# A change to a kernel

A Trainium2 kernel in Tile. Each change is traced through the code before it is run; then its result is given, and at the end why.

## The inputs

From the reference program:

~~~python
D_MODEL = 1024
BATCH = 1
SEQ = 256
DEPTH = 2
MLA_HEADS = 16
MLA_Q_RANK = 384
MLA_KV_RANK = 256
MLA_NOPE = 64
MLA_ROPE = 32
MLA_QK = MLA_NOPE + MLA_ROPE
MLA_V = 64
ROPE_THETA = 10000.0
Q_BLOCK = 128
GLA_HEADS = 4
GLA_DK = D_MODEL // 2 // GLA_HEADS
GLA_DV = D_MODEL // GLA_HEADS
GLA_GATE_RANK = 16
GLA_TAU = 16.0
GLA_CHUNK = 64
PEER_HEADS = 8
PEER_NKEYS = 128
PEER_EXPERTS = PEER_NKEYS * PEER_NKEYS
PEER_QDIM = 128
PEER_HALF = PEER_QDIM // 2
PEER_TOPK = 16
PEER_BLOCK = 128
NORM_EPS = 1e-6
N_MLA = (DEPTH + 1) // 2
N_GLA = DEPTH // 2
DEPTH_2 = 1
CHUNK = 64
D_CONV = 1024
CONV_WIDTH = 3
HEAD_DIM = 64
N_HEADS = 16
D_ATT = N_HEADS * HEAD_DIM
N_GROUPS = 4
EXPERTS_PER_GROUP = 8
N_EXPERTS = N_GROUPS * EXPERTS_PER_GROUP
TOP_K = 2
D_EXPERT = 512
MOE_BLOCK = 256
EPS = 1e-6
SPLITS = (D_CONV, D_CONV, D_CONV, D_ATT, D_ATT, D_ATT, N_HEADS, D_MODEL, D_MODEL)
D_IN_PROJ = sum(SPLITS)
_drawn_inputs = setup_inputs
def setup_inputs(seed=0):
    out = dict(first_inputs(seed))
    for name, value in second_inputs(seed + 1).items():
        if name != "x":
            out[name + "_2"] = value
    return out
def setup_inputs(seed=0):
    import zlib
    import numpy as np
    out = dict(_drawn_inputs(seed))
    spreads = {}
    factors = {'gla_b_g': 3.02, 'conv_b_2': 4.092, 'norm_final_g_2': 2.881}
    for name, (base, spread) in spreads.items():
        noise = np.random.default_rng([zlib.crc32(name.encode()), seed]).standard_normal(out[name].shape)
        drawn = base * np.exp(spread * noise) if base else spread * noise
        out[name] = __import__('jax').numpy.asarray(drawn.astype(out[name].dtype))
    for name, factor in factors.items():
        out[name] = (out[name] * factor).astype(out[name].dtype)
    return out
~~~

## The kernel

This version passes the check below. Parts that the changes do not touch are left out, as marked.

~~~python
import itertools
import math
from contextlib import ExitStack, contextmanager
import numpy as np
import concourse.bass as bass
import concourse.tile as tile
from concourse import mybir
FT = mybir.dt.float32
FR = mybir.dt.float32r
BF = mybir.dt.bfloat16
I32 = mybir.dt.int32
U32 = mybir.dt.uint32
AF = mybir.ActivationFunctionType
OP = mybir.AluOpType
AX = mybir.AxisListType
PSUM = bass.MemoryType.PSUM
NEG = -1.0e30
COLS = {}
def _col(name, n):
    COLS[name] = (sum(v[1] for v in COLS.values()), n)
for _n, _k in (("qk_g", 2), ("b_g", 4), ("g_on", 2), ("conv_w", 24), ("conv_b", 8), ("b_forget", 1), ("fin", 8)):
    _col(_n, _k)
NCOLS = sum(v[1] for v in COLS.values())
def _chunks(v):
    return np.ascontiguousarray(v.reshape(-1, 128).T)
def _pack_units(u):
    n = u.shape[0]
    if n % 2:
        u = np.concatenate([u, np.zeros((1,) + u.shape[1:], u.dtype)])
    u = u.reshape(-1, 2, 128, 512).transpose(0, 2, 1, 3)
    return np.ascontiguousarray(u).reshape(-1, 128, 1024)
def pack_tok(w):
    k, n = w.shape
    u = w.reshape(k // 128, 128, n // 512, 512).transpose(2, 0, 1, 3)
    return _pack_units(u.reshape(-1, 128, 512))
def pack_T(w):
    k, n = w.shape
    a = w.reshape(k // 128, 128, n // 128, 128).transpose(2, 1, 0, 3)
    return np.ascontiguousarray(a).reshape(n // 128, 128, k)
def pack_inputs(I):
# ... lines 41 to 44 left out
    def put(name, a):
        s, n = COLS[name]
        cols[:a.shape[0], s:s + n] = a
# ... lines 48 to 54 left out
    put("b_forget", np.tile(I["b_forget_2"], 6).reshape(96, 1))
    o["cols"] = cols
    o["rows"] = np.ascontiguousarray(np.stack([I["attn_norm_g"][0], I["ffn_norm_g"][0], I["attn_norm_g"][1],
                                               I["ffn_norm_g"][1], I["norm_mix_g_2"], I["norm_ffn_g_2"]]))
    o["qn"] = np.concatenate([gq[64:], gk[64:]])
# ... lines 60 to 85 left out
    o["mx_f"] = np.ascontiguousarray(np.tile(f, (1, 1, 6))).reshape(128, 768)
# ... lines 87 to 96 left out
class InOrder:
    def __init__(self, tc, engine):
        self.tc, self.engine, self.last = tc, engine, None
    def __getattr__(self, name):
        f = getattr(self.engine, name)
        def g(*a, **k):
            r = f(*a, **k)
            if self.last is not None:
                self.tc.add_manual_dep(r.ins, self.last, mybir.DependencyInfo(
                    mybir.DependencyClass.NoSync, mybir.DependencyReason.DATA), reason="in order")
            self.last = r.ins.name
            return r
        return g
class K:
    def __init__(self, tc, ins, es):
        self.tc, self.nc, self.i = tc, tc.nc, ins
        nc = self.nc
        self.cp = es.enter_context(tc.tile_pool(name="cp", bufs=1))
        self.pp = es.enter_context(tc.tile_pool(name="pp", bufs=1))
        cp = self.cp
        self.h = self.pp.tile([128, 2, 1024], FT, name="h", tag="h")
        self.cols = cp.tile([128, NCOLS], FT, name="cols")
        self.iota = cp.tile([128, 128], FT, name="iota")
        nc.gpsimd.iota(self.iota, pattern=[[1, 128]], base=0, channel_multiplier=0,
                       allow_small_or_imprecise_dtypes=True)
        self.diag = cp.tile([128, 128], FT, name="diag")
        nc.gpsimd.iota(self.diag, pattern=[[1, 128]], base=0, channel_multiplier=-1,
                       allow_small_or_imprecise_dtypes=True)
        self.mhalf = cp.tile([128, 1], FT, name="mhalf")
        nc.gpsimd.memset(self.mhalf, -0.5)
        self.ident = cp.tile([128, 128], FT, name="ident")
        nc.vector.tensor_scalar(self.ident, self.diag, 0.0, None, op0=OP.is_equal)
        self.flip = 0
        self.ssq = {}
        self.psum = es.enter_context(tc.tile_pool(name="banks", bufs=1, space=PSUM, reuse_waits="tile"))
        self.ahead = []
        self.NQ, self.NG, self.LEAD, self.LATE, self.BG = 2, 10, 13, 36, 1.0
        self.xb = {}
        self.MP, self.G1, self.G2, self.G3, self.G4, self.BK = 34, 0, 4, 2, 1, 3
        self.CP, self.QS, self.KS = 0, 1, 0
        self.gate = None
        self.junk = None
        self.WN, self.W0, self.WL = 5, 12, 4
        self.W1, self.W2 = 20, 13
        self.NRAW, self.NHL, self.NHL1 = 4, 12, 12
    def iotas(self):
        self.iota4 = self.rp.tile([128, 128, 4], BF, name="iota4")
        self.nc.vector.tensor_copy(self.iota4, self.iota[:, :, None].to_broadcast([128, 128, 4]))
    def consts(self):
        self.nc.sync.dma_start(self.cols, self.i["cols"])
    def col(self, name, j=0, p=128):
        s, n = COLS[name]
        return self.cols[:p, s + j:s + j + 1]
    def ps(self, tag="ps"):
        tag = tag if tag in self.banks else ("tp" if tag == "ps" else "ps")
        k = self.banks[tag].pop(0)
        self.banks[tag].append(k)
        return self.bank(k)
    def bank(self, k):
        return self.psum.tile([128, 512], FT, name="ps", tag=f"bank{k}", bufs=1)
    def keep_h(self):
        self.h = self.pp.tile([128, 2, 1024], FT, name="h", tag="h")
        for b in range(2):
            for n in range(2):
                self.nc.gpsimd.tensor_copy(self.h[:, b, n * 512:n * 512 + 1], self.x[1][:, 7, 255:256].bitcast(FT))
                self.copy(self.h[:, b, n * 512:(n + 1) * 512], self.y[b][n])
    def residual(self, banks):
        out = []
        for b, k in banks:
            p = self.bank(k)
            n = len(out) % 2
            self.nc.tensor.matmul(p, self.ident, self.h[:, b, n * 512:(n + 1) * 512], start=True, stop=False,
                                  skip_group_check=True)
            out.append(p)
        return out
    def acc(self):
        return self.ps("acc" if "acc" in self.banks else "ps")
    def rings(self, name):
        return self.tc.tile_pool(name=name, bufs=1, reuse_waits="tile")
    def experts_pool(self):
        return self.tc.tile_pool(name="we", bufs=1, reuse_waits="tile")
    def run(self, out):
        with self.rings("ld") as self.lp:
            with self.rings("r0") as self.rp:
                self.iotas()
                self.mla()
                self.experts()
            with self.experts_pool() as self.wp:
                with self.rings("r1") as self.rp:
                    self.NHL = self.NHL1
                    self.mixer()
                self.moe(out)
    @contextmanager
    def phase(self, name, **banks):
        self.banks = {k: list(v) for k, v in banks.items()}
        with self.tc.tile_pool(name=name, bufs=1, reuse_waits="tile") as mp:
            yield mp
    def raw(self, name="raw"):
        return self.lp.tile([128, 1024], FT, name=name, tag="raw", bufs=self.NRAW)
    def load(self, src, n=1024):
        t = self.raw()
        if self.gate is not None:
            self.nc.gpsimd.tensor_copy(t[:96, 0:1], self.gate)
        self.nc.sync.dma_start(t[:, :n], src)
        return t
    def copy(self, out, src):
        self.flip ^= 1
        if self.flip:
            self.nc.scalar.activation(out, src, AF.Copy)
        else:
            self.nc.vector.tensor_copy(out, src)
    def split(self, src, n=512, pool=False):
        nc = self.nc
        H = self.rp.tile([128, 512], FR, name="wh", tag="hl", bufs=self.NHL)
        L = self.rp.tile([128, 512], FR, name="wl", tag="hl", bufs=self.NHL)
        nc.scalar.activation(H[:, :n], src, AF.Copy)
        e = nc.gpsimd if pool else nc.vector
        e.tensor_tensor(L[:, :n], src, H[:, :n].bitcast(FT), op=OP.subtract)
        return H, L
    def split_to(self, H, L, src, scale=None):
        nc = self.nc
        if scale is None:
            nc.scalar.activation(H, src, AF.Copy)
            nc.vector.tensor_tensor(L, src, H.bitcast(FT), op=OP.subtract)
        else:
            nc.scalar.activation(H, src, AF.Copy, scale=scale)
            nc.vector.scalar_tensor_tensor(L, src, scale, H.bitcast(FT), op0=OP.mult, op1=OP.subtract)
    def units(self, src, pool=False):
        for t in range(src.shape[0]):
            r = self.load(src[t])
            for u in range(2):
                yield self.split(r[:, u * 512:(u + 1) * 512], pool=pool)
    def mm3(self, out, aH, aL, bH, bL, start, stop, **kw):
        mm = self.nc.tensor.matmul
        mm(out, aH, bH, start=start, stop=False, **kw)
        mm(out, aL, bH, start=False, stop=False, **kw)
        mm(out, aH, bL, start=False, stop=stop, **kw)
    def rstd1(self, out, ss, n):
        nc = self.nc
        nc.vector.tensor_scalar(out, ss, 1.0 / n, 1e-6, op0=OP.mult, op1=OP.add)
        nc.gpsimd.tensor_tensor(out, out, self.mhalf, op=OP.pow)
    def square(self, b, n, src):
        if n == 0:
            self.ssq[b] = self.pp.tile([128, 4], FT, name="st", tag="st", bufs=4)
        j = self.junk = self.pp.tile([128, 512], BF, name="junk", tag="junk")
        self.nc.scalar.activation(j, src, AF.Square, scale=1.0 / 32, accum_out=self.ssq[b][:, n:n + 1])
    def load_gain(self, k, tile=None):
        a = self.i["rows"]
        self.grow = self.raw("grow") if tile is None else tile
        self.nc.sync.dma_start(self.grow, bass.AP(tensor=a.tensor, offset=a.offset + k * 1024, ap=[[0, 128], [1, 1024]]))
    def normed(self, b, xn=None, src=None):
        nc = self.nc
        xn = self.raw("xn") if xn is None else xn
        src = src or self.y[b]
        if b not in self.ssq:
            for n in range(2):
                self.square(b, n, src[n])
        st = self.ssq.pop(b)
        nc.vector.tensor_scalar(st[:, 2:3], st[:, 0:1], st[:, 1:2], 1e-6, op0=OP.add, op1=OP.add)
        nc.gpsimd.tensor_tensor(st[:, 3:4], st[:, 2:3], self.mhalf, op=OP.pow)
        for n in range(2):
            s = slice(n * 512, (n + 1) * 512)
            nc.vector.scalar_tensor_tensor(xn[:, s], src[n], st[:, 3:4], self.grow[:, s], op0=OP.mult, op1=OP.mult)
        return xn
    def warm(self, p, src, n, lhs=None):
        if lhs is None:
            lhs = self.iota4.rearrange("p a b -> p (a b)")[:, 0:128] if src.dtype == BF else self.ident
        out = p[:lhs.shape[-1], :int(np.prod(src.shape[1:]))]
        if len(src.shape) == 3:
            out = out.rearrange("p (a b) -> p a b", a=src.shape[1])
        for _ in range(n):
            self.nc.tensor.matmul(out, lhs, src, start=True, stop=True, skip_group_check=True)
    def x_tile(self, b, name="x"):
        t = self.lp.tile([128, 2, 8, 128], FR, name=name, tag=("xH", "xL")[b])
        return t[:, 0], t[:, 1]
    def norm_b(self, b, xn=None, tags=("ps", "ps"), warm=0):
        xn = self.normed(b, xn)
        self.xb[b] = self.x_tile(b)
        self.tok_T(xn, None, *self.xb[b], None, tags, warm)
    def norm_T(self, tags, src=None, bufs=(None, None), first=False):
        xH = self.lp.tile([128, 8, 256], FR, name="xH", tag="xH")
        xL = self.lp.tile([128, 8, 256], FR, name="xL", tag="xL")
        for b in range(2):
            xn = self.normed(b, bufs[b], src and src[b])
            self.tok_T(xn, b, xH, xL, None, tags[b], self.WN if b and not first else 0)
        self.x = xH, xL
    def proj_tok(self, xH, xL, nk, src, n, evac, it=None, gain=None):
        it = it or self.units(src)
        for j in range(n // 512):
# ... lines 286 to 289 left out
            for c in range(nk):
                if last and c == nk - 4:
                    self.load_gain(*gain)
                kept.append((c, next(it)))
                if last and nk - 4 <= c < nk - 1:
                    continue
                for b in range(2):
                    s = slice(b * 128, (b + 1) * 128)
                    for k, (wH, wL) in kept:
                        self.mm3(ps[b], xH[:, k, s], xL[:, k, s], wH, wL, k == 0 and not add, k == nk - 1,
# ... lines 300 to 303 left out
    def proj_T(self, xH, xL, src, n, evac, it=None):
        it = it or self.units(src)
        for j in range(n // 128):
            p = self.ps()
            for c in range(8):
                if c % 4 == 0:
                    wH, wL = next(it)
                s = slice((c % 4) * 128, (c % 4 + 1) * 128)
                self.mm3(p[:, :256], wH[:, s], wL[:, s], xH[:, c, :], xL[:, c, :], c == 0, c == 7)
            evac(j, p[:, :256])
    def sums(self, j, b, p):
        self.square(b, j, p)
    def causal(self, pool):
        nc = self.nc
        m = pool.tile([128, 384], BF, name="cmask")
        nc.vector.tensor_scalar(m[:, 0:128], self.diag, 0.0, NEG, op0=OP.is_gt, op1=OP.mult)
        nc.vector.memset(m[:, 128:256], 0.0)
        nc.vector.tensor_copy(m[:, 256:384], m[:, 0:128])
        return m
    def attention(self, pool, mask, scores, v, scale, oH, oL, qs=None, between=None, lent=None):
        nc = self.nc
        parts = ((0, slice(0, 128)), (1, slice(128, 384)))
        probs = {}
        lent = lent or [pool.tile([128, 4, 384], FT, name=n) for n in ("sm", "pr")]
        def front(hp):
            for hd in (2 * hp, 2 * hp + 1):
# ... lines 330 to 332 left out
                mx = pool.tile([128, 10], FT, name="mx", bufs=6)
# ... lines 334 to 350 left out
        def back(hp):
            po = self.ps("po")
            for e in range(2):
# ... lines 354 to 356 left out
                for k in range(3):
                    nc.tensor.transpose(pt[:, k * 128:(k + 1) * 128], pr[:, k * 128:(k + 1) * 128], self.ident)
                pT = pool.tile([128, 384], FT, name="pT", bufs=3)
                self.copy(pT, pt[:, :384])
                o = po[e * 64:(e + 1) * 64, :]
                nc.tensor.matmul(o[:, 0:256], v(0, hd), pT[:, 0:256], start=True, stop=False, skip_group_check=True)
                nc.tensor.matmul(o[:, 128:256], v(1, hd), pT[:, 256:384], start=False, stop=True,
                                 skip_group_check=True)
            self.split_to(oH[:, hp, :], oL[:, hp, :], po[:, :256])
# ... lines 366 to 372 left out
    def mla(self):
        nc, tc = self.nc, self.tc
        with self.phase("mla", acc=(0, 1), tp=(2, 3), sc=(4, 5), po=(6, 7)) as mp:
            nb = mp.tile([128, 3, 1024], FT, name="nb", tag="sq")
            nb = [nb[:, k, :] for k in range(3)]
            nc.sync.dma_start(self.h[:, 0, :], self.i["x"][0])
            self.load_gain(0, nb[2])
            nc.sync.dma_start(self.h[:, 1, :], self.i["x"][1])
            self.warm(self.ps("po"), self.iota4.rearrange("p a b -> p (a b)"), self.W0)
            self.norm_T((("tp", "tp"), ("po", "po")),
                        [[self.h[:, b, n * 512:(n + 1) * 512] for n in range(2)] for b in range(2)], nb, first=True)
            def row(name, n):
                t = mp.tile([128, n], FT, name=name)
                a = self.i[name]
                nc.sync.dma_start(t, bass.AP(tensor=a.tensor, offset=a.offset, ap=[[0, 128], [1, n]]))
                return t
            xH, xL = self.x
            acc = [[self.ps("acc"), self.ps("acc")], [self.ps("sc"), self.ps("sc")]]
            cuts = (slice(0, 384), slice(384, 672))
            kept = []
            for c in range(8):
                if c == 2:
                    self.consts()
                    qn, lg = row("qn", 64).rearrange("p (k h d) -> p k h d", k=2, h=2), row("lat_g", 640)
                    posi = mp.tile([128, 2], I32, name="posi")
                    nc.sync.dma_start(posi, self.i["pos"])
                r = self.load(self.i["w_down"][c], 672)
                kept.append((c, [self.split(r[:, w], w.stop - w.start) for w in cuts]))
                if c == 6:
                    continue
                for b in range(2):
                    s = slice(b * 128, (b + 1) * 128)
                    for k, parts in kept:
                        for i, w in enumerate(cuts):
# ... lines 407 to 410 left out
            posf = mp.tile([128, 2], FT, name="posf")
            nc.vector.tensor_copy(posf, posi)
            inv = mp.tile([128, 16], FT, name="inv")
            fr = np.float32(10000.0) ** (-np.arange(16, dtype=np.float32) / np.float32(16))
            for k in range(16):
                nc.gpsimd.memset(inv[:, k:k + 1], float(fr[k]))
            ang = mp.tile([128, 2, 16], FT, name="ang")
            for b in range(2):
                nc.vector.tensor_scalar(ang[:, b, :], inv, posf[:, b:b + 1], None, op0=OP.mult)
            tr = mp.tile([128, 2, 16], FT, name="tr")
            tu = mp.tile([128, 2, 16], FT, name="tu")
# ... lines 422 to 437 left out
            tabs = mp.tile([128, 2, 2, 2, 2, 16], FT, name="tabs")
            for f, src in enumerate((tu, ang)):
                for k in range(2):
                    nc.gpsimd.tensor_tensor(tabs[:, k, f], qn[:, k, :, None, :].to_broadcast([128, 2, 2, 16]),
                                            src[:, None, :, :].to_broadcast([128, 2, 2, 16]), op=OP.mult)
            def rope(x, k, nh):
                shp = [128, 2, nh, 16]
                tab = lambda f, half: tabs[:, k, f, half, :, None, :].to_broadcast(shp)
                tt = [mp.tile([128, 2, 8, 16], FT, name=f"t{i}", bufs=2)[:, :, :nh, :] for i in range(4)]
                lo, hi = x[:, :, :, 0:16], x[:, :, :, 16:32]
                nc.vector.tensor_tensor(tt[0], lo, tab(0, 0), op=OP.mult)
                nc.vector.tensor_tensor(tt[1], hi, tab(1, 1), op=OP.mult)
                nc.gpsimd.tensor_tensor(tt[2], hi, tab(0, 1), op=OP.mult)
                nc.gpsimd.tensor_tensor(tt[3], lo, tab(1, 0), op=OP.mult)
                nc.vector.tensor_tensor(lo, tt[0], tt[1], op=OP.subtract)
                nc.vector.tensor_tensor(hi, tt[2], tt[3], op=OP.add)
            st = mp.tile([128, 2, 5], FT, name="lst")
            junk = mp.tile([128, 384], BF, name="junk")
            lat = mp.tile([128, 2, 640], FT, name="lat")
            kr = mp.tile([128, 2, 1, 32], FT, name="kr")
            qlH = mp.tile([128, 3, 256], FR, name="qlH")
            qlL = mp.tile([128, 3, 256], FR, name="qlL")
            klH = mp.tile([128, 2, 256], FR, name="klH")
            klL = mp.tile([128, 2, 256], FR, name="klL")
            for b in range(2):
# ... lines 463 to 465 left out
                nc.vector.tensor_scalar(st[:, b, 2:4], st[:, b, 0:2], 1e-6, None, op0=OP.add)
                nc.gpsimd.tensor_tensor(st[:, b, 2:4], st[:, b, 2:4], self.mhalf.to_broadcast([128, 2]), op=OP.pow)
                nc.vector.scalar_tensor_tensor(lat[:, b, 384:640], a1, st[:, b, 3:4], lg[:, 384:640], op0=OP.mult,
                                               op1=OP.mult)
                nc.vector.scalar_tensor_tensor(lat[:, b, 0:384], a0, st[:, b, 2:3], lg[:, 0:384], op0=OP.mult,
                                               op1=OP.mult)
                s = slice(b * 128, (b + 1) * 128)
                for n, o, H, L in ((2, 384, klH, klL), (3, 0, qlH, qlL)):
                    p = self.ps()
                    if n == 2:
                        self.warm(p, junk, self.WL)
                    for c in range(n):
                        nc.tensor.transpose(p[:, c * 128:(c + 1) * 128], lat[:, b, o + c * 128:o + (c + 1) * 128],
                                            self.ident)
                    self.split_to(H[:, :, s], L[:, :, s], p[:, :n * 128].rearrange("p (c t) -> p c t", c=n))
# ... lines 481 to 485 left out
            q = mp.tile([128, 2, 16, 96], FT, name="q")
            k = mp.tile([128, 2, 16, 96], FT, name="k")
            v = mp.tile([128, 2, 1024], FT, name="v")
            sq = mp.tile([128, 3072], FT, name="sq", tag="sq")
# ... lines 490 to 492 left out
            ss = mp.tile([128, 2, 16], FT, name="ss")
            rk = mp.tile([128, 2, 16], FT, name="rk")
            rq = mp.tile([128, 2, 16], FT, name="rq")
            half = lambda n: self.mhalf[:, :, None].to_broadcast([128, 2, n])
            def kv_proj(t, ev, tag, pool):
                r = self.load(self.i["w_ukv"][t])
                ws = [self.split(r[:, c * 512:(c + 1) * 512], pool=pool) for c in range(2)]
                for b in range(2):
                    p = self.ps(tag)
                    s = slice(b * 128, (b + 1) * 128)
                    for c in range(2):
                        self.mm3(p, klH[:, c, s], klL[:, c, s], *ws[c], c == 0, c == 1)
                    ev(b, p)
            def k_proj(g, tag, pool):
                hs = slice(8 * g, 8 * g + 8)
                def ev(b, p):
                    p = p.rearrange("p (h d) -> p h d", d=64)
                    nc.scalar.activation(sqk[:, b], p, AF.Square, scale=96.0 ** -0.5)
                    nc.scalar.activation(k[:, b, hs, 0:64], p, AF.Copy)
                kv_proj(g, ev, tag, pool)
                step = 4 if self.KS >> g & 1 else 8
                for h0 in range(0, 8, step):
                    hs = slice(8 * g + h0, 8 * g + h0 + step)
                    nc.vector.tensor_reduce(ss[:, :, hs], sqk[:, :, h0:h0 + step, :], axis=AX.X, op=OP.add)
                    nc.vector.scalar_tensor_tensor(ss[:, :, hs], ss[:, :, hs], 1e-6,
                                                   st[:, :, 4:5].to_broadcast([128, 2, step]), op0=OP.add, op1=OP.add)
                    nc.gpsimd.tensor_tensor(rk[:, :, hs], ss[:, :, hs], half(step), op=OP.pow)
                    for b in range(2):
                        r = rk[:, b, hs, None]
                        nc.vector.tensor_tensor(k[:, b, hs, 0:64], k[:, b, hs, 0:64], r.to_broadcast([128, step, 64]),
                                                op=OP.mult)
                        nc.gpsimd.tensor_tensor(k[:, b, hs, 64:96], kr[:, b].to_broadcast([128, step, 32]),
                                                r.to_broadcast([128, step, 32]), op=OP.mult)
            def v_proj(g, tag, pool):
                kv_proj(2 + g, lambda b, p: self.copy(v[:, b, g * 512:(g + 1) * 512], p), tag, pool)
            def q_proj(g, pc, tag, pool):
# ... lines 529 to 533 left out
                for b in range(2):
                    s = slice(b * 128, (b + 1) * 128)
                    for c in range(3):
                        self.mm3(p[:, b * 256:(b + 1) * 256], qlH[:, c, s], qlL[:, c, s], *ws[c], c == 0, c == 2)
                p = p.rearrange("p (b c) -> p b c", b=2)
                c0 = (3 * g + pc) * 256
                if self.CP:
                    nc.scalar.activation(qf[:, :, c0:c0 + 256], p, AF.Copy)
                else:
                    self.copy(qf[:, :, c0:c0 + 256], p)
                nc.scalar.activation(sqq[:, :, pc * 256:(pc + 1) * 256], p, AF.Square)
            def q_chain(h0, n):
                hs = slice(h0, h0 + n)
                c0 = h0 % 8 * 96
                rope(q[:, :, hs, 64:96], 0, n)
                nc.vector.tensor_reduce(rq[:, :, hs], sqq[:, :, c0:c0 + n * 96].rearrange("p b (h d) -> p b h d", d=96),
                                        axis=AX.X, op=OP.add)
                nc.vector.tensor_scalar(rq[:, :, hs], rq[:, :, hs], 96e-6, None, op0=OP.add)
                nc.gpsimd.tensor_tensor(rq[:, :, hs], rq[:, :, hs], half(n), op=OP.pow)
            oH = mp.tile([128, 8, 256], FR, name="oH")
            oL = mp.tile([128, 8, 256], FR, name="oL")
# ... lines 555 to 565 left out
            def prep(hp):
# ... lines 567 to 587 left out
                for i, (nm, src) in enumerate((("q", q), ("k", k))):
                    p = self.ps("tp")
                    pv = p.rearrange("p (h b t) -> p h b t", h=2, b=2)
                    for e in range(2):
                        for b in range(2):
                            nc.tensor.transpose(pv[:96, e, b, :], src[:, b, 2 * hp + e, :], self.ident)
                    d = mp.tile([96, 2, 256], FT, name=nm + "T", bufs=3)
                    g = self.col("qk_g", i, 96)
                    if i:
                        nc.scalar.activation(d.rearrange("p h t -> p (h t)"), p[:96, :], AF.Copy, scale=g)
                    else:
                        nc.vector.tensor_scalar(d.rearrange("p h t -> p (h t)"), p[:96, :], g, None, op0=OP.mult)
                    qk[nm] = d
                    first.setdefault(nm, d)
            def scores(hd, p):
                qT, kT, e = qk["q"], qk["k"], hd % 2
                nc.tensor.matmul(p[:, 0:128], qT[:, e, 0:128], kT[:, e, 0:128], start=True, stop=True)
                nc.tensor.matmul(p[:, 128:384], qT[:, e, 128:256], kT[:, e, :], start=True, stop=True)
            nb = mp.tile([128, 3, 1024], FT, name="nb", tag="sq")
            nb = [nb[:, k, :] for k in range(3)]
# ... lines 608 to 615 left out
            self.xs = [self.rp.tile([128, 1024], FT, name="xs", tag=f"xs{b}") for b in range(2)]
# ... lines 617 to 620 left out
    def experts(self):
        nc, tc = self.nc, self.tc
        mm = nc.tensor.matmul
        y = self.y
        with self.phase("peer", ps=(6, 7), pq=(2, 3)) as mp:
            V = InOrder(tc, nc.vector)
            n_a = [16 // (a + 1) for a in range(16)]
            offs = np.concatenate([[0], np.cumsum(n_a)])
            NC = int(offs[-1])
            ct = mp.tile([128, 3, 16], FT, name="ct")
            for j in range(1, 16):
                nc.gpsimd.memset(ct[:, 0, j - 1:j], float(offs[j]))
                nc.gpsimd.memset(ct[:, 1, j - 1:j], float(n_a[j - 1]))
            nc.gpsimd.iota(ct[:, 2, 0:15], pattern=[[1, 15]], base=1, channel_multiplier=0,
                           allow_small_or_imprecise_dtypes=True)
            ready, qs, keys, left, its = [], {}, {}, {}, {(0, 0): self.queries}
# ... lines 637 to 639 left out
            def query(l, b, h):
                if (l, b, h) in qs:
                    return
                if l not in keys:
                    keys[l] = mp.tile([128, 256], FT, name="sk", bufs=2)
                    nc.sync.dma_start(keys[l], self.i[f"sk{l}"])
                it = its.setdefault((l, b), None) or self.units(self.i[f"pq{l}"])
                its[l, b] = it
                ws = [next(it), next(it)]
                for b in ((0, 1) if l == 0 else (b,)):
                    q = qs[l, b, h] = mp.tile([128, 128], FT, name=f"qT{b}", bufs=8 if b else 3)
                    xH, xL = self.xb[b]
                    p = self.ps("pq")
                    for c in range(8):
                        wH, wL = ws[c // 4]
                        s = slice((c % 4) * 128, (c % 4 + 1) * 128)
                        self.mm3(p[:, :128], wH[:, s], wL[:, s], xH[:, c, :], xL[:, c, :], c == 0, c == 7)
                    nc.scalar.activation(q, p[:, :128], AF.Copy)
                    yield
            def route(l, b, hs):
                n = len(hs)
                new = lambda name, *shape, dt=FT, bufs=1: mp.tile([128, n, *shape], dt, name=name, bufs=bufs)
                top, tix = new("top", 2, 16), new("tix", 2, 16, dt=U32)
                for u, h in enumerate(hs):
                    p = self.ps("pq")
                    mm(p[:, :256], qs[l, b, h], keys[l], start=True, stop=True)
                    s = mp.tile([128, 256], FT, name="sc", bufs=3)
                    nc.scalar.activation(s, p[:, :256], AF.Copy)
                    for c in range(2):
                        sv = s[:, c * 128:(c + 1) * 128]
# ... lines 670 to 728 left out
            def prepare(l, b, hs):
                for h in hs:
                    yield from query(l, b, h)
                yield from route(l, b, hs)
            def meet(l, b, idx, gate):
                hs = mp.tile([128, self.NQ], FT, name="hs", bufs=6)
                got = []
                for k in range(self.NQ):
                    g = mp.tile([128, 2, 1024], FT, name="g", bufs=self.NG)
                    nc.gpsimd.indirect_dma_start(out=g.rearrange("p a b -> p (a b)"), out_offset=None,
                                                 in_=self.i[f"puv{l}"],
                                                 in_offset=bass.IndirectOffsetOnAxis(ap=idx[:, k:k + 1], axis=0))
                    V.tensor_tensor_reduce(g[:, 0, :], g[:, 0, :], self.xs[b], 1.0, 0.0, op0=OP.mult,
                                           op1=OP.add, accum_out=hs[:, k:k + 1])
# ... lines 743 to 745 left out
                w = mp.tile([128, self.NQ], FT, name="w", bufs=6)
                nc.scalar.activation(w, hs, AF.Gelu)
                V.tensor_tensor(w, w, gate, op=OP.mult)
                for k, g in enumerate(got):
                    d = mp.tile([128, 128], FT, name="dw", bufs=5)
                    nc.scalar.activation(d, self.ident, AF.Copy, scale=w[:, k:k + 1])
                    left[l, b] -= 1
                    for n in range(2):
# ... lines 754 to 758 left out
            def dots(batches):
                for t in batches:
                    yield from meet(*t)
# ... lines 762 to 767 left out
            state = self.pp.tile([128, 2, 1024], FT, name="S", tag="h").rearrange("p a (b c) -> p (a b) c", c=256)
# ... lines 769 to 796 left out
                        n = (slot - begin) * parts // max(1, end - begin)
                        while due < n and slot < end:
                            next(step, None)
                            due += 1
                        if slot < end:
                            break
                        for _ in step:
                            pass
                        plan.pop(0)
                        step = None
            nb = [mp.tile([128, 2, 1024], FT, name="g", bufs=self.NG).rearrange("p a b -> p (a b)")[:, :1024]
                  for _ in range(3)]
            self.load_gain(4, nb[2])
            self.norm_T((("ps", "ps"), ("pq", "pq")), y, nb)
    def gla(self, mp, b, S):
        nc = self.nc
        mm = nc.tensor.matmul
        y = self.y[b]
        new = lambda name, *shape, dt=FT, tag=None, bufs=1: mp.tile([128, *shape], dt, name=name, tag=tag or "g" + name,
                                                                    bufs=bufs)
        some = lambda name: new(name, 4, 128, tag="ga", bufs=6)
        self.load_gain(2)
        self.norm_b(b)
        yield 1
        xH, xL = self.xb[b]
        g2 = self.load(self.i["gla_gl"], 128)
        gl, g2 = g2[:, :128], g2[:16, 512:]
        nc.sync.dma_start(g2, self.i["gla_g2"])
        glH, glL = self.split(gl, 128)
        p = self.ps()
        for c in range(8):
            s = slice(c * 16, (c + 1) * 16)
            self.mm3(p[:16, :128], glH[:, s], glL[:, s], xH[:, c, :], xL[:, c, :], c == 0, c == 7)
        glT = new("glT", 128)[:16, :]
        nc.scalar.activation(glT, p[:16, :128], AF.Copy)
        yield 1
        z, e = some("z"), some("e")
        p = self.ps()
        for h in range(4):
            mm(p[:, h * 128:(h + 1) * 128], g2[:, h * 128:(h + 1) * 128], glT, start=True, stop=True)
        for h in range(4):
            nc.vector.tensor_scalar(z[:, h, :], p[:, h * 128:(h + 1) * 128], self.col("b_g", h), None, op0=OP.add)
        yield 1
# ... lines 840 to 857 left out
        def proj(out):
            for c in range(8):
                wH, wL = next(it)
                self.mm3(out, xH[:, c, :], xL[:, c, :], wH, wL, c == 0, c == 7)
                yield 1
        def turned(name):
            p = self.ps()
            yield from proj(p)
            t = some(name)
            nc.scalar.activation(t.rearrange("p h t -> p (h t)"), p, AF.Copy)
            p = self.ps()
            for h in range(4):
                nc.tensor.transpose(p[:, h * 128:(h + 1) * 128], t[:, h, :], self.ident)
            return p.rearrange("p (h t) -> p h t", h=4)
        p = yield from turned("qt")
# ... lines 873 to 882 left out
        for h in range(4):
            nc.tensor.transpose(p[:, h * 128:(h + 1) * 128], kd[:, h, :], self.ident)
        nc.scalar.activation(kdt.rearrange("p h t -> p (h t)"), p, AF.Copy)
        yield 1
        keep = new("keep", 128)
        nc.vector.tensor_scalar(keep, self.diag, 0.0, None, op0=OP.is_ge)
        nc.vector.memset(keep[0:64, 64:128], 0.0)
        att = some("att")
        nc.gpsimd.memset(att, 0.0)
        p = self.ps()
        for h in range(4):
# ... lines 894 to 898 left out
        for j in range(4):
            p = self.ps()
            yield from proj(p)
            s = slice((j % 2) * 512, (j % 2 + 1) * 512)
            nc.scalar.activation((v, r)[j // 2][:, s], p, AF.Silu if j > 1 else AF.Copy)
        for h in range(4):
            hv = slice(h * 256, (h + 1) * 256)
            for c in range(2 if b == 0 else 1):
                rw = slice(c * 64, (c + 1) * 64)
                p = self.ps()
                mm(p[:, :256], kdt[rw, h, :], v[rw, hv], start=True, stop=True)
# ... lines 910 to 920 left out
            for c in range(2):
                if b or c:
                    rw = slice(c * 64, (c + 1) * 64)
                    mm(p[rw, :256], qd[:, h, rw], self.S_of(S, h, 2 * b + c - 1), start=False, stop=True,
                       skip_group_check=True)
            st = new("gst", 2, bufs=4)
            junk = new("junk", 256)
            nc.scalar.activation(junk, p[:, :256], AF.Square, accum_out=st[:, 0:1])
            self.rstd1(st[:, 1:2], st[:, 0:1], 256)
            nc.vector.scalar_tensor_tensor(r[:, hv], p[:, :256], st[:, 1:2], r[:, hv], op0=OP.mult, op1=OP.mult)
            yield 1
        oH, oL = self.x_tile(b, "o")
        self.tok_T(r, None, oH, oL, lambda c: self.col("g_on", c % 2))
        yield 1
        it = self.units(self.i["gla_wo"])
        for n in range(2):
            for c in range(8):
                wH, wL = next(it)
                self.mm3(y[n], oH[:, c, :], oL[:, c, :], wH, wL, False, c == 7, skip_group_check=True)
                yield 1
            self.square(b, n, y[n])
        self.load_gain(3)
        self.xs[b] = self.rp.tile([128, 1024], FT, name="xs", tag=f"xs{b}")
        self.norm_b(b, self.xs[b])
        yield 1
    def S_of(self, S, h, c):
        return S[:, h, c % 2, :]
    def tok_T(self, src, b, H, L, scale, tags=("ps", "ps"), warm=0):
        nc = self.nc
        s = slice(None) if b is None else slice(b * 128, (b + 1) * 128)
        for g in range(2):
            p = self.ps(tags[g])
            if g == 0:
                self.warm(p, self.junk, warm)
            for c in range(4):
                nc.tensor.transpose(p[:, c * 128:(c + 1) * 128], src[:, (4 * g + c) * 128:(4 * g + c + 1) * 128],
                                    self.ident)
            if scale is None:
                self.split_to(H[:, 4 * g:4 * g + 4, s], L[:, 4 * g:4 * g + 4, s], p.rearrange("p (c t) -> p c t", c=4))
            else:
                for c in range(4):
                    self.split_to(H[:, 4 * g + c, s], L[:, 4 * g + c, s], p[:, c * 128:(c + 1) * 128],
                                  scale(4 * g + c))
    def log_sigmoid(self, z, e):
        nc = self.nc
        nc.vector.tensor_scalar(e, z, -1.0, None, op0=OP.mult)
        nc.vector.tensor_tensor(e, e, z, op=OP.min)
        nc.scalar.activation(e, e, AF.Exp)
        nc.scalar.activation(e, e, AF.Ln, bias=1.0)
        nc.vector.scalar_tensor_tensor(z, z, 0.0, e, op0=OP.min, op1=OP.subtract)
    def mixer(self):
        nc, tc = self.nc, self.tc
        with self.phase("mix", ps=(2, 3, 6), sc=(4, 5), tp=(7,), po=(0, 1)) as mp:
# ... lines 974 to 978 left out
            for c in range(8):
                fH, fL = fs[c // 4]
                s = slice((c % 4) * 96, (c % 4 + 1) * 96)
                self.mm3(p[:96, :256], fH[:, s], fL[:, s], xH[:, c, :], xL[:, c, :], c == 0, c == 7)
            small = lambda n, dt=FT: mp.tile([96, 256], dt, name=n)
            def lent(n, tag):
                return mp.tile([128, 258 if tag == "zp" else 256], FT, name=n, tag=tag, bufs=2)[:96, :256]
# ... lines 986 to 991 left out
            sel = mp.tile([96, 12], FT, name="sel")
            E = mp.tile([96, 16], FT, name="E")
# ... lines 994 to 1012 left out
            v = mp.tile([128, 2, 1024], FT, name="v")
# ... lines 1014 to 1016 left out
            oH = mp.tile([128, 8, 256], FR, name="oH")
            oL = mp.tile([128, 8, 256], FR, name="oL")
            mask = self.causal(mp)
            def scores(hd, p):
                r = slice((hd % 2) * 64, (hd % 2 + 1) * 64)
                qT, kT = keep["q"], keep["k"]
                qb = mp.tile([96, 256], BF, name="qb", bufs=2)
                nc.vector.tensor_scalar(qb, qc, E[:, hd:hd + 1], None, op0=OP.mult)
                mm = nc.tensor.matmul
                mm(p[:, 0:128], qb[:, 0:128], kc[:, 0:128], start=True, stop=False)
                mm(p[:, 0:128], qT[r, 0:128], kT[r, 0:128], start=False, stop=True)
                mm(p[:, 128:384], qb[:, 128:256], kc, start=True, stop=False)
                mm(p[:, 128:384], qT[r, 128:256], kT[r, :], start=False, stop=True)
            def ev_qk(i, p):
                j, k = divmod(i, 2)
                t = mp.tile([128, 256], FT, name="qk", bufs=5)
                nc.scalar.activation(t, p, AF.Copy, scale=1.0 if k else 0.125)
                keep["qk"[k]] = t
            qku = self.units(self.i["mx_qk"])
            def between(hp):
                self.proj_T(xH, xL, None, 256, ev_qk, qku)
                if hp > 1:
                    self.prefetch(oH[:, hp - 2, 0:1], 1)
            self.attention(mp, mask, scores, lambda b, hd: v[:, b, hd * 64:(hd + 1) * 64], 1.0, oH, oL, None, between,
                           [mp.tile([128, 2048], FT, name=n, tag=n)[:, :1536].rearrange("p (k s) -> p k s", k=4)
                            for n in ("ycH", "ycL")])
            self.y = [self.residual(((0, 0), (0, 1))), self.residual(((1, 4), (1, 5)))]
            ycH = mp.tile([128, 8, 256], FR, name="ycH")
            ycL = mp.tile([128, 8, 256], FR, name="ycL")
            def ev_conv(i, p):
                j, k = divmod(i, 3)
                if k == 0:
                    cu = mp.tile([128, 256], FT, name="cu", bufs=2)
                    nc.scalar.activation(cu, p, AF.Copy)
                    keep["cu"] = cu
                elif k == 1:
                    zp = mp.tile([128, 258], FT, name="zp", bufs=2)
                    nc.gpsimd.memset(zp[:, 0:2], 0.0)
                    nc.vector.tensor_tensor(zp[:, 2:258], p, keep["cu"], op=OP.mult)
                    ac = mp.tile([128, 256], FT, name="ac", bufs=2)
# ... lines 1057 to 1068 left out
            mc = mp.tile([128, 8, 256], FT, name="mc", tag="v")
            gates = lambda: mp.tile([128, 256], FT, name="gt", tag="ac", bufs=2)
            def ev_gate(_, p):
                keep["g"] = gates()
                nc.scalar.activation(keep["g"], p, AF.Sigmoid)
# ... lines 1074 to 1079 left out
            mH = mp.tile([128, 8, 256], FR, name="mH", tag="ycH")
            mL = mp.tile([128, 8, 256], FR, name="mL", tag="ycL")
            it = self.units(self.i["mx_gatt"])
            def ev_m(j):
                def f(_, p):
                    t = mp.tile([128, 256], FT, name="m", tag="cu", bufs=2)
                    nc.vector.tensor_tensor(t, p, keep["g"], op=OP.mult)
                    nc.vector.tensor_tensor(t, t, mc[:, j, :], op=OP.add)
                    self.split_to(mH[:, j, :], mL[:, j, :], t)
                return f
# ... lines 1090 to 1093 left out
    def expert_src(self, n):
        q, n = divmod(n, 48)
        if n < 32:
            k, n = divmod(n, 16)
            return self.i["e_gu"][4 * q + n % 4, 4 * k + n // 4]
        return self.i["e_dn"][4 * q + n % 4, (n - 32) // 4]
    def prefetch(self, after, n):
        for _ in range(n):
            if len(self.ahead) == self.W1:
                return
            wt = self.wp.tile([128, 1024], FT, name="we", bufs=self.W1)
            self.nc.gpsimd.tensor_copy(wt[:, 0:1], after.bitcast(FT))
            self.nc.sync.dma_start(wt, self.expert_src(len(self.ahead)))
            self.ahead.append(wt)
    def moe(self, out):
        nc, tc = self.nc, self.tc
        y = self.y
        with self.phase("moe", ps=(2, 3, 6, 7)) as mp:
            rw = self.load(self.i["router"], 288)
            lg = mp.tile([128, 2, 40], FT, name="lg")
            nc.gpsimd.memset(lg[:, :, 36:40], -3.0e38)
            tri = mp.tile([128, 128], BF, name="tri")
            nc.gpsimd.tensor_scalar(tri, self.diag, 0.0, None, op0=OP.is_gt)
            ones = mp.tile([128, 128], BF, name="ones")
            nc.gpsimd.memset(ones, 1.0)
            xn = mp.tile([128, 2, 1024], FT, name="xnk")
            xT = mp.tile([128, 8, 256], FT, name="xT")
            xgs = xT.rearrange("p c t -> p (c t)").rearrange("p (k c t) -> p k c t", k=2, c=8)
            mm = nc.tensor.matmul
            for b in range(2):
                self.normed(b, xn[:, b, :])
                for g in range(2):
                    p = self.ps()
                    for c in range(4):
                        nc.tensor.transpose(p[:, c * 128:(c + 1) * 128],
                                            xn[:, b, (4 * g + c) * 128:(4 * g + c + 1) * 128], self.ident)
                    self.copy(xT[:, 4 * g:4 * g + 4, b * 128:(b + 1) * 128], p.rearrange("p (c t) -> p c t", c=4))
# ... lines 1131 to 1134 left out
            sel = mp.tile([128, 2, 8, 4], FT, name="sel")
            les = mp.tile([128, 2, 8], FT, name="les")
            t8 = mp.tile([128, 2, 2, 8], FT, name="t8")
            i8 = mp.tile([128, 2, 2, 8], U32, name="i8")
            f8 = mp.tile([128, 2, 2, 8], FT, name="f8")
            oh = mp.tile([128, 2, 4], FT, name="ohg")
            ex = mp.tile([128, 2, 2], FT, name="ex")
            def top(k, src):
                for b in range(2):
                    nc.vector.max(t8[:, b, k, :], src(b))
                for b in range(2):
                    nc.vector.max_index(i8[:, b, k, :], t8[:, b, k, :], src(b))
                nc.vector.tensor_copy(f8[:, :, k, 0:2], i8[:, :, k, 0:2])
# ... lines 1148 to 1158 left out
            M = mp.tile([128, 2, 32], BF, name="M")
            Mk = mp.tile([128, 2, 2, 32], FT, name="Mk")
# ... lines 1161 to 1170 left out
            rank = mp.tile([128, 2, 32], FT, name="rank")
# ... lines 1172 to 1174 left out
            def slots(q):
                D = mp.tile([128, 2, 4, 32], FT, name="D", bufs=2)
                for b in range(2):
                    for e in range(4):
                        nc.vector.tensor_scalar(D[:, b, e, :], self.iota[:, 0:32],
                                                rank[:, b, 4 * q + e:4 * q + e + 1], None, op0=OP.is_equal)
                return D
            first = [slots(0)]
            mx = mp.tile([128, 2, 2], FT, name="mx")
            pg = mp.tile([128, 2, 4], FT, name="pg")
            pr = mp.tile([128, 2, 8], FT, name="pr")
            wk = mp.tile([128, 2, 2], FT, name="wk")
            w1 = mp.tile([128, 2, 1], FT, name="w1")
            W = mp.tile([128, 2, 32], FT, name="W")
# ... lines 1189 to 1203 left out
            nr = mp.tile([128, 2], FT, name="nr")
            nri = mp.tile([128, 2], I32, name="nri")
# ... lines 1206 to 1209 left out
            NW, NR = self.W1, self.W1 + self.NRAW
            spare = {}
            def expert(n, last, first):
                n %= last
                if n < NW:
                    if first and len(self.ahead):
                        return self.ahead.pop(0)
                    return self.wp.tile([128, 1024], FT, name="we", bufs=NW)
                if n < NR:
                    return self.raw()
                if n < NR + self.W2:
                    return mp.tile([128, 1024], FT, name="we", bufs=self.W2)
                j, k = divmod(n - NR - self.W2, 2)
                if k == 0:
                    pool, tag = ((self.lp, "xH"), (self.lp, "xL"), (self.pp, "h"))[j]
                    spare["t"] = pool.tile([128, 2, 1024], FT, name="wx", tag=tag)
                return spare["t"][:, k, :]
            def weights(first):
                last = NR + self.W2 + (6 if first else 4)
                for n in range(384):
                    ready = first and len(self.ahead) > 0
                    wt = expert(n, last, first)
                    if not ready:
                        nc.sync.dma_start(wt, self.expert_src(n))
                    yield wt
            def experts(once):
                wts = weights(once)
                for q in range(8):
                    D = first.pop() if first else slots(q)
                    Dw = mp.tile([128, 2, 4, 32], FT, name="Dw", bufs=2)
# ... lines 1240 to 1254 left out
                    C = mp.tile([128, 2, 128], FT, name="C", bufs=2)
# ... lines 1256 to 1273 left out
                    hid = mp.tile([128, 512], FT, name="hid")
# ... lines 1275 to 1279 left out
                    hT = mp.tile([128, 4, 128], FT, name="hT")
# ... lines 1281 to 1291 left out
                    ys = mp.tile([128, 1024], FT, name="ys")
# ... lines 1293 to 1299 left out
            fin = self.pp.tile([128, 2, 1024], FT, name="fin", tag="h")
            sq1 = fin[:, 1, 512:640]
            c32 = mp.tile([128, 1], FT, name="c32")
# ... lines 1303 to 1315 left out
            junk = self.pp.tile([128, 512], BF, name="junk", tag="junk")
            for b in range(2):
                st = self.pp.tile([128, 4], FT, name="st", tag="st", bufs=4)
                xn = mp.tile([128, 1024], FT, name="we", bufs=self.W2)
# ... lines 1320 to 1333 left out
def kernel(**inputs):
# ... lines 1335 to 1339 left out
    for name, a in packed.items():
        arrays[f"in_{name}_dram"] = a
        ins[name] = nc.dram_tensor(f"in_{name}_dram", a.shape, mybir.dt.from_np(a.dtype), kind="ExternalInput").ap()
    out = nc.dram_tensor("out_0_dram", (2, 128, 1024), FT, kind="ExternalOutput").ap()
# ... lines 1344 to 1350 left out
~~~

## The check

Each version is built for the chip and then run in the instruction-level simulator with its race detector on. The run must end, and the outputs must be finite and agree with the reference within bounds. A version can fail by a data race, a semaphore race, a deadlock, NaN or inf, wrong values, a read of memory that it has not written, or a refusal by the build. The simulator fills memory that was never written with NaN and refuses most reads of bytes that still belong to an earlier tile. Tile gives a tile its slot at its first write; tiles of one tag take their slots in the order in which the code first writes them, while other ready work may be reordered; a deadlock over slots is found when the kernel is built.

## Change 1, to the kernel above

~~~diff
--- before.py
+++ after.py
@@ -141,6 +141,8 @@
         self.NRAW, self.NHL, self.NHL1 = 4, 12, 12
     def iotas(self):
         self.iota4 = self.rp.tile([128, 128, 4], BF, name="iota4")
+        self.one1 = self.rp.tile([1, 128], FT, name="one1")
+        self.nc.gpsimd.memset(self.one1, 1.0)
         self.nc.vector.tensor_copy(self.iota4, self.iota[:, :, None].to_broadcast([128, 128, 4]))
     def consts(self):
         self.nc.sync.dma_start(self.cols, self.i["cols"])
@@ -244,6 +246,16 @@
         a = self.i["rows"]
         self.grow = self.raw("grow") if tile is None else tile
         self.nc.sync.dma_start(self.grow, bass.AP(tensor=a.tensor, offset=a.offset + k * 1024, ap=[[0, 128], [1, 1024]]))
+    def spread_gain(self, k):
+        a = self.i["rows"]
+        t = self.raw("gr")
+        self.nc.sync.dma_start(t[:1, :], bass.AP(tensor=a.tensor, offset=a.offset + k * 1024, ap=[[0, 1], [1, 1024]]))
+        self.grow = self.raw("grow")
+        for n in range(2):
+            s = slice(n * 512, (n + 1) * 512)
+            p = self.ps()
+            self.nc.tensor.matmul(p, self.one1, t[:1, s], start=True, stop=True)
+            self.nc.scalar.activation(self.grow[:, s], p, AF.Copy)
     def normed(self, b, xn=None, src=None):
         nc = self.nc
         xn = self.raw("xn") if xn is None else xn
@@ -815,7 +827,7 @@
         new = lambda name, *shape, dt=FT, tag=None, bufs=1: mp.tile([128, *shape], dt, name=name, tag=tag or "g" + name,
                                                                     bufs=bufs)
         some = lambda name: new(name, 4, 128, tag="ga", bufs=6)
-        self.load_gain(2)
+        self.spread_gain(2)
         self.norm_b(b)
         yield 1
         xH, xL = self.xb[b]
@@ -939,7 +951,7 @@
                 self.mm3(y[n], oH[:, c, :], oL[:, c, :], wH, wL, False, c == 7, skip_group_check=True)
                 yield 1
             self.square(b, n, y[n])
-        self.load_gain(3)
+        self.spread_gain(3)
         self.xs[b] = self.rp.tile([128, 1024], FT, name="xs", tag=f"xs{b}")
         self.norm_b(b, self.xs[b])
         yield 1
~~~

### Trace

1. The diff, hunk by hunk.
 - `iotas`: a new tile `one1`, [1, 128] fp32, in the pool `r0` (`self.rp`), and a GpSimd memset to 1.0.
 - `spread_gain(k)`: a raw tile `gr` (tag `raw`, 4 slots), a DMA of one 1024-element row into its partition 0, a raw tile `grow`, two PSUM tiles from `self.ps()`, two matmuls, two ScalarE copies.
 - `gla` start: `load_gain(2)` becomes `spread_gain(2)`.
 - `gla` end: `load_gain(3)` becomes `spread_gain(3)`.

2. `self.one1 = self.rp.tile([1, 128], FT, name="one1")`. Is it written before it is read, and still alive then? `run` calls `self.iotas()` directly after opening `r0`; the memset covers all 128 elements of partition 0. The reads are in `gla`, reached in the phase `peer` of `experts()`; `self.S_of`, `self.xb` and the `peer` banks tie it there. The exact driving loop is left out. `with self.rings("r0") as self.rp:` encloses both `mla` and `experts`, so the pool is open. The tag `one1` comes from its own name, with one tile ever made on it, so no later tile takes the slot. The memset is in SBUF, which GpSimd may write. Closed by the `with` block.

3. Space. A partition of `one1` is 128 × 4 = 512 bytes, reserved on every partition. The growth is small, and the totals of `peer` and `mla` cannot be formed because parts of `route` and `mla` are left out. The raw ring keeps `NRAW` = 4 slots, so `gr` adds no bytes. A small residual doubt stays here.

4. The DMA: `self.nc.sync.dma_start(t[:1, :], bass.AP(... offset=a.offset + k * 1024, ap=[[0, 1], [1, 1024]]))`. Do shape and range hold? The source is 1 × 1024 elements, the destination [1, 1024] fp32. `rows` stacks six rows: index 0 attn 0, 1 ffn 0, 2 attn 1, 3 ffn 1, 4 and 5 the second model's. For k = 2 elements 2048 to 3071 are read, for k = 3 elements 3072 to 4095, both within 6144. The step of 0 has count 1 and is on the source, so no element of the destination is named twice. Same dtype, so no cast on the SP queue. Only partition 0 is written, and only `t[:1, s]` is read, with s = 0:512 and 512:1024: both halves written. No never-written byte is touched.

5. The matmul: `matmul(p, self.one1, t[:1, s], start=True, stop=True)`. Operand legality: the stationary operand is [1, 128], the moving one [1, 512], both fp32 and both starting at partition 0, both SBUF. The contraction is 1, the output 128 partitions × 512 fp32 = 2 KiB, one bank, as the Trainium skill's PSUM page limits a matmul output. The result is `one1.T @ t`, so out[p, j] = 1.0 × gain[j]: the same value on all 128 partitions, which is what the broadcast DMA gave. Both operands are FT rather than FR, so no float32r view drops bits of the gain. Any small fp32 multiplication effect would be far smaller than a rounding to bf16. The value is the right one.

6. The PSUM banks. In `peer`, `ps=(6, 7), pq=(2, 3)`. Suspicion: does `start=True` clear the written-bits of an open group? By the Trainium skill on PSUM, such a matmul clears the bits of the whole 2 KiB bank on the quadrants it writes, and here those are all four. The y accumulators must therefore be elsewhere. The lines that choose them in `mla` are left out; but every `ps` use in `gla` itself already issues `start=True` work or full-width transposes into banks 6 and 7, and `self.psum.tile(..., tag=f"bank{k}", bufs=1)` gives each bank one live tile. A y held in 6 or 7 could not coexist with the next tile of that tag. So the new matmuls only meet earlier, finished `ps` tiles.

7. Are `ps` tiles of `gla` open at the two call sites? First call: it is the first statement of `gla` that emits work, so nothing of this generator is open. Second call: the preceding `mm3` calls go to `y[n]`; the last `ps` tiles were taken in `tok_T(r, ...)`, whose `split_to` calls read them before. There is no `yield` within `spread_gain`, so query and route work cannot come between its two tiles, and their printed `self.ps("pq")` uses 2 and 3 anyway. With the list [6, 7], trip n = 0 takes 6 and trip n = 1 takes 7; the list is [6, 7] again, so the alternation after it is as before. With the list [7, 6] the order is 7, 6, likewise restored. Bank reuse then waits for the ScalarE copy of each, which precedes the next use in program order.

8. The copy: `nc.scalar.activation(self.grow[:, s], p, AF.Copy)`. ScalarE may read PSUM; the destination is fp32 SBUF. Trips 0 and 1 write columns 0:512 and 512:1024, hence all 128 × 1024 of `grow`. `normed` reads `self.grow[:, s]` in the same halves. The writer and reader share the tile object, so Tile orders them.

9. The raw ring: can it deadlock with 4 slots? First call: `gr` (1), `grow` (2), then `xn = self.raw("xn")` (3). `gr` ends at the second matmul, `grow` and `xn` end with `normed` and `tok_T`. At most three of four are live together. Could a half-used tile of another generator add two more? In `query`, `ws = [next(it), next(it)]` takes both halves of a loaded tile with no `yield` between, so a query tile is finished in program order before anything else runs. The `gla` generator's own `it` is not active at the first call. At the second, `units(gla_wo)` has been stepped 2 × 8 = 16 times; if it has 8 tiles, both halves of the last are split. `gla_wo` packs 1024 × 1024 as 16 units in 8 tiles, matching. `xn` is then `self.xs[b]`, outside the ring, so two slots suffice. The `gla_gl` tile that lasts over a yield is loaded after the first call and read last long before the second.

10. A cycle through the PE queue? The new matmuls wait on the DMA into `gr`, which waits on a raw slot freed by earlier splits; those may wait on `hl` slots freed by earlier matmuls. Each edge leads back in program order. `grow` first being written by ScalarE rather than DMA changes nothing: its write depends on `gr`, first written earlier. `V = InOrder(...)` chains only its own DVE calls in trace order. No edge points forward.

11. A stale gain? `self.grow` is replaced at each call, and each is followed at once by `norm_b(b)` without a yield. For b = 0 and b = 1 the pairs are (2, 3) and (2, 3), as before. At the end of `peer`, `load_gain(4, nb[2])` sets it anew. Later reads never meet the new tiles.

12. Weighing. No fault was found. The riskiest new access is the matmul with `start=True` into banks 6 and 7 amid the open y accumulation; it closes with `ps=(6, 7)` with one tile per bank tag and no yield in `spread_gain`. The next is the third live raw tile, which four slots hold. What remains is the 512 bytes of `one1` in a total that cannot be formed. The forecast is that the version passes.

Verdict before the run: it passes the check (chance of passing: 88 in 100).

### Result

The version passed the check. It also gave the right result on a Trainium2 chip.

## Why change 1 passed

A near version was refused by the build:

~~~text
ValueError: Not enough space for pool "moe" with 84.96875 kb per partition, max_allocated=0 in MemoryType.SB. There was 84.46875 kb per partition left
  Pool allocated at kernel.py:194
  line 1357, in kernel: with ExitStack() as es:
~~~

From that version to this one:

~~~diff
--- before.py
+++ after.py
@@ -142,5 +142,5 @@
     def iotas(self):
         self.iota4 = self.rp.tile([128, 128, 4], BF, name="iota4")
-        self.one1 = self.cp.tile([1, 128], FT, name="one1")
+        self.one1 = self.rp.tile([1, 128], FT, name="one1")
         self.nc.gpsimd.memset(self.one1, 1.0)
         self.nc.vector.tensor_copy(self.iota4, self.iota[:, :, None].to_broadcast([128, 128, 4]))
~~~

The place where this change could most easily break is the home of the ones row. `self.one1 = self.rp.tile([1, 128], FT, name="one1")` puts it in pool `r0`, which `run` opens around `iotas`, `mla` and `experts` and closes before `mixer` and `moe`. All reads of `one1` lie in `gla`, before that close, so its lifetime suffices.

The near version differs only in `self.cp.tile`. The pool `cp` is entered on the kernel's ExitStack and still takes space when `moe` is allocated. A [1, 128] fp32 tile reserves 128 × 4 = 512 bytes on every partition. The message says that `moe` needs 84.96875 kb with 84.46875 kb left: short by exactly 0.5 kb, which is that row. In `r0` those bytes are back before `moe` opens. The rule comes from the code's pool scopes and the message.

The data path holds too: `self.ps()` takes banks 6 and 7, and both halves of `grow` are written by the two ScalarE copies before `normed` reads them.

The trace in hindsight. The forecast was right. Step 2 gave the lifetime of `one1` in `r0`. Step 3 left space open: "The growth is small, and the totals of `peer` and `mla` cannot be formed"; it named the pools inside `r0` but not that `moe`, outside it, is spared the 512 bytes. The pass settles that doubt.

Step 9 states "`gla_wo` packs 1024 × 1024 as 16 units in 8 tiles, matching" as fact, though the packing call is left out. The arithmetic fits `_pack_units` and the 16 units that `gla` takes, so the statement is unproved from the print rather than false. Step 6 has to infer that y lies outside banks 6 and 7, because the lines that choose its banks are left out, and the driving loop of step 2 is unseen.

To carry over. When a change adds even a small constant tile, check which pool holds it and which later pools open while that pool is still alive; a row on one partition costs its bytes on all of them.
